# A change to a kernel

A Trainium2 kernel in Tile for eight cores. Each change is traced through the code before it is run; then its result is given, and at the end why.

## The inputs

From the reference program:

~~~python
D_MODEL = 1024
BATCH = 1
SEQ = 1024
DEPTH = 1
HEAD_DIM = 64
D_MIX = D_MODEL
DIFF_HEADS = (3 * D_MIX) // (8 * HEAD_DIM)
DIFF_DV = HEAD_DIM
DIFF_DK = HEAD_DIM // 2
DSA_HEADS = (3 * D_MIX) // (8 * HEAD_DIM)
DSA_DH = HEAD_DIM
DSA_LATENT = 2 * HEAD_DIM
N_IDX_HEADS = 8
D_IDX = 64
DSA_TOPK_MAX = 256
RET_HEADS = D_MIX // HEAD_DIM - DIFF_HEADS - DSA_HEADS
RET_DK = HEAD_DIM
RET_DV = HEAD_DIM
RET_CHUNK = 128
Q_BLOCK = 128
ROPE_BASE = 10000.0
NORM_EPS = 1e-6
NEG = -1e30
IDX_SCALE = (N_IDX_HEADS ** -0.5) * (D_IDX ** -0.5)
IN_SIZES = (
    DIFF_HEADS * 2 * DIFF_DK,
    DIFF_HEADS * 2 * DIFF_DK,
    DIFF_HEADS * DIFF_DV,
    DSA_HEADS * DSA_DH,
    DSA_LATENT,
    N_IDX_HEADS * D_IDX,
    D_IDX,
    N_IDX_HEADS,
    RET_HEADS * RET_DK,
    RET_HEADS * RET_DK,
    RET_HEADS * RET_DV,
    D_MIX,
)
IN_COLS = sum(IN_SIZES)
kernel_name = "hymba_style_diff_dsa_retention_trunk"
_drawn_inputs = setup_float32
def setup_float32(seed: int = 0) -> dict:
    key = jax.random.key(0)
    ks = jax.random.split(key, 11)
    f32 = jnp.float32
    x = jax.random.normal(ks[0], (BATCH, SEQ, D_MODEL), f32)
    attn_norm = 1.0 + 0.02 * jax.random.normal(ks[1], (DEPTH, D_MODEL), f32)
    w_in = jax.random.normal(ks[2], (DEPTH, D_MODEL, IN_COLS), f32) * D_MODEL ** -0.5
    diff_lambda = 0.1 * jax.random.normal(ks[3], (DEPTH, 4, DIFF_DK), f32)
    diff_norm = 1.0 + 0.02 * jax.random.normal(ks[4], (DEPTH, DIFF_DV), f32)
    kv_norm = 1.0 + 0.02 * jax.random.normal(ks[5], (DEPTH, DSA_LATENT), f32)
    w_uk = jax.random.normal(ks[6], (DEPTH, DSA_HEADS, DSA_DH, DSA_LATENT), f32) * DSA_LATENT ** -0.5
    w_uv = jax.random.normal(ks[7], (DEPTH, DSA_HEADS, DSA_LATENT, DSA_DH), f32) * DSA_LATENT ** -0.5
    ret_norm = 1.0 + 0.02 * jax.random.normal(ks[8], (DEPTH, RET_DV), f32)
    w_out = jax.random.normal(ks[9], (DEPTH, D_MIX, D_MODEL), f32) * (D_MIX ** -0.5) * (2 * DEPTH) ** -0.5
    final_norm = 1.0 + 0.02 * jax.random.normal(ks[10], (D_MODEL,), f32)
    return {"x": x, "attn_norm": attn_norm, "w_in": w_in, "diff_lambda": diff_lambda,
            "diff_norm": diff_norm, "kv_norm": kv_norm, "w_uk": w_uk, "w_uv": w_uv,
            "ret_norm": ret_norm, "w_out": w_out, "final_norm": final_norm}
def setup_float32(seed=0):
    import zlib
    import numpy as np
    out = dict(_drawn_inputs(seed))
    spreads = {}
    factors = {'attn_norm': 4.254,
     'diff_lambda': 3.831,
     'diff_norm': 8.0,
     'kv_norm': 8.0,
     'ret_norm': 8.0,
     'final_norm': 2.922}
    for name, (base, spread) in spreads.items():
        noise = np.random.default_rng([zlib.crc32(name.encode()), seed]).standard_normal(out[name].shape)
        drawn = base * np.exp(spread * noise) if base else spread * noise
        out[name] = __import__('jax').numpy.asarray(drawn.astype(out[name].dtype))
    for name, factor in factors.items():
        out[name] = (out[name] * factor).astype(out[name].dtype)
    return out
def setup_inputs():
    return {k: jnp.asarray(v).astype(jnp.bfloat16) for k, v in setup_float32(0).items()}
~~~

## The kernel

This version passes the check below.

~~~python
import math
import ml_dtypes
import numpy as np
import concourse.bass as bass
from concourse import mybir
from concourse.libnrt import PhysicalAddress, get_dma_mask_from_physical, logical_to_physical_core_id
BF = mybir.dt.bfloat16
F32 = mybir.dt.float32
FH = mybir.dt.float16
A = mybir.AluOpType
AF = mybir.ActivationFunctionType
AX = mybir.AxisListType
NB = 16
C_DQ, C_DK, C_DV, C_SQ, C_CKV, C_IQ, C_IK, C_IW = 0, 384, 768, 1152, 1536, 1664, 2176, 2240
C_RQ, C_RK, C_RV, C_G, C_END = 2248, 2504, 2760, 3016, 4040
EPS = 1e-6
NEG = -1e30
def input_shard_spec():
    return {}
def tables():
    S = 1024
    t = np.arange(128)
    j, i = t // NB, t % NB
    inv = 10000.0 ** (-np.arange(32, dtype=np.float64) / 32)
    logg = np.log(1.0 - 2.0 ** (-5.0 - np.arange(4, dtype=np.float64)))
    f = np.zeros((8, 128, 1024 + 512), np.float32)
    b = np.zeros((8, 128, 128 + NB), np.float32)
    key = np.zeros((8, 128), np.int64)
    for c in range(8):
        key[c] = 128 * j + 16 * c + i
    kt = np.arange(128)
    for c in range(8):
        tok = key[c]
        ks = key.reshape(-1)
        f[c, :, :1024] = np.where(ks[None, :] <= tok[:, None], -1e-30 * ks[None, :], NEG)
        ang = tok[:, None].astype(np.float64) * inv[None, :]
        gq = np.exp((tok[:, None] - 512.0) * logg[None, :])
        gk = np.exp((512.0 - tok[:, None]) * logg[None, :]) * 64 ** -0.5
        g = np.concatenate([gq, gk], 1)
        f[c, :, 1024:1280] = (np.cos(ang)[:, None, :] * g[:, :, None]).reshape(128, 256)
        f[c, :, 1280:1536] = (np.sin(ang)[:, None, :] * g[:, :, None]).reshape(128, 256)
        b[c, :, :128] = np.where(kt[None, :] <= 16 * c + i[:, None], 0.0, NEG)
        b[c, :, 128:] = (kt[:, None] <= 16 * c + np.arange(NB)[None, :]).astype(np.float32)
    return f, b.astype(ml_dtypes.bfloat16)
def kernel(tc, ins, outs):
    nc = tc.nc
    V, S, P, T = nc.vector, nc.scalar, nc.gpsimd, nc.tensor
    ALL = [list(range(8))]
    ftab, btab = tables()
    ftab_d = nc.inline_tensor(ftab, name="ftab")
    btab_d = nc.inline_tensor(btab, name="btab")
    ident_d = nc.inline_tensor(np.eye(128, dtype=np.float32), name="ident")
    iot_d = nc.inline_tensor(np.tile(np.arange(8, dtype=np.float32) * 1e30, (128, 1)).astype(np.float32), name="iot")
    import contextlib
    with contextlib.ExitStack() as es:
        sb = es.enter_context(tc.sbuf_pool(name="sb", bufs=1))
        wk = es.enter_context(tc.sbuf_pool(name="wk", bufs=2))
        ps = es.enter_context(tc.psum_pool(name="ps", bufs=2))
        ET = mybir.EngineType
        def t_(shape, dt=F32, name=None, tag=None):
            return sb.tile(shape, dt, name=name, tag=tag or name)
        def mm(shape=(128, 512), dt=F32, name="mm"):
            return ps.tile(list(shape), dt, name=name, tag="mm", bufs=2)
        def acc(shape=(128, 512), dt=F32, name="acc"):
            return ps.tile(list(shape), dt, name=name, tag="acc", bufs=2)
        def s2():
            return ps.tile([128, 2, 512], F32, name="s2", tag="s2", bufs=2)
        ld = nc.sync.dma_start
        xv = ins["x"][0].rearrange("(j r i) d -> r j i d", j=8, r=8, i=NB)
        wv = ins["w_in"][0].rearrange("(k p) c -> p k c", p=128)
        wov = ins["w_out"][0].rearrange("(k p) c -> p k c", p=128)
        def wtile(name, c0, c1):
            return t_([128, 8, c1 - c0], BF, name)
        def wload(w, c0, c1, k0, k1):
            ld(out=w[:, k0:k1, :], in_=wv[:, k0:k1, c0:c1])
        def after(w, dep):
            V.tensor_copy(w, dep)
        ms = es.enter_context(contextlib.ExitStack())
        ms.enter_context(tc.manual_schedule(engines={ET.PE, ET.Activation, ET.DVE, ET.Pool, ET.SP}))
        ik_all = t_([128, 8, 2, 128], BF, "ik_all")
        c1 = tc.collective(replica_groups=ALL, shared_outs=[ik_all[:]], sems=1)
        cc1 = c1.__enter__()
        wA = wtile("wA", C_CKV, C_RQ)
        wload(wA, C_CKV, C_RQ, 0, 2)
        idf = t_([128, 128], F32, "idf")
        ld(out=idf[:], in_=ident_d[:])
        gcol8 = t_([8, 128], BF, "gcol8")
        ld(out=gcol8[:], in_=ins["attn_norm"][0].rearrange("(k p) -> k p", p=128))
        pid = nc.sync.partition_id()
        x_sb = t_([128, 1024], BF, "x_sb")
        ld(out=x_sb[:], in_=xv[bass.ds(pid, 1)].rearrange("r j i d -> (r j) i d"))
        wload(wA, C_CKV, C_RQ, 2, 5)
        wload(wA, C_CKV, C_RQ, 5, 8)
        fc = t_([128, 1536], F32, "fc")
        ld(out=fc[:, 0:1024], in_=ftab_d[bass.ds(pid, 1), :, 0:1024].rearrange("r p c -> (r p) c"))
        wB = wtile("wB", C_DK, C_DV)
        wV = wtile("wV", C_DV, C_SQ)
        ld(out=wB[:], in_=wv[:, :, C_DK:C_DV])
        small = t_([128, 1024 + 64 + 128 + 64 + 128], BF, "small")
        def bload(off, ap, n):
            ld(out=small[:, off:off + n], in_=ap.partition_broadcast(128))
        bload(1088, ins["kv_norm"][0], 128)
        bload(1024, ins["diff_norm"][0], 64)
        bload(1216, ins["ret_norm"][0], 64)
        bload(1280, ins["diff_lambda"][0].rearrange("a b -> (a b)"), 128)
        iot = t_([128, 8], F32, "iot")
        ld(out=iot[:], in_=iot_d[:])
        bc = t_([128, 128 + NB], BF, "bc")
        ld(out=bc[:], in_=btab_d[bass.ds(pid, 1)].rearrange("r p c -> (r p) c"))
        wC = wtile("wC", C_RQ, C_G)
        wD = wtile("wD", C_DQ, C_DK)
        wE = wtile("wE", C_SQ, C_CKV)
        wG = wtile("wG", C_G, C_END)
        wO = t_([128, 8, 1024], BF, "wO")
        wuk = t_([128, 3, 128], BF, "wuk")
        wuv = t_([128, 6, 64], BF, "wuv")
        onesb = t_([128, 128], BF, "onesb")
        V.memset(onesb[:], 1.0)
        warm = t_([128, 512], BF, "warm")
        V.memset(warm[:], 0.0)
        S.activation(warm[0:1, 0:1], onesb[0:1, 0:1], AF.Exp)
        wp = acc()
        for _ in range(11):
            T.matmul(wp[:], onesb[:], warm[:], start=True, stop=True)
        eighth = t_([128, 1], FH, "eighth")
        V.memset(eighth[:], 0.125)
        mT = t_([128, 4, 128], FH, "mT")
        mV = t_([128, 518], FH, "mV")
        mR = t_([128, 2, 128], BF, "mR")
        mW = t_([128, 256], FH, "mW")
        iks = t_([128, 4, 64], BF, "iks")
        rqB = t_([128, 2, 2, 128], BF, "rqB")
        qD = t_([128, 4, 3, 128], FH, "qD")
        nmd = t_([128, 4, 96], BF, "nmd")
        V.memset(mT[96:128, 0:4, :], 1.0)
        V.memset(mV[:, 0:390], 1.0)
        V.memset(iks[:, 3, :], 0.0)
        V.memset(qD[:], 0.0)
        V.memset(rqB[:], 0.0)
        V.memset(nmd[:], 0.0)
        onesf = t_([128, 128], F32, "onesf")
        P.memset(onesf[:], 1.0)
        mhalf = t_([128, 16], F32, "mhalf")
        P.memset(mhalf[:], -0.5)
        epsc = t_([128, 1], F32, "epsc")
        P.memset(epsc[:], EPS)
        NR = 8
        c3 = t_([128, NR], F32, "c3")
        for r in range(NR):
            P.memset(c3[:, r:r + 1], 3.0 ** -(r + 1))
        pTs = [t_([128, 12, 128], FH, f"pT{k}") for k in range(4)]
        P.memset(pTs[3][:, :, 0:NB * 7], 0.0)
        P.memset(pTs[2][:, :, 0:NB * 6], 0.0)
        idb = t_([128, 128], BF, "idb")
        V.tensor_copy(idb[:], idf[:])
        idh = t_([128, 128], FH, "idh")
        V.tensor_copy(idh[:], idf[:])
        def rstd(out, ssq, scale, n):
            P.tensor_scalar(out, ssq, scale, EPS, A.mult, A.add)
            P.tensor_tensor(out, out, mhalf[:, :n], A.pow)
        gt = mm((128, 8), BF, "gt")
        T.transpose(gt[:], gcol8[:], idb[0:8, 0:8])
        gcol = t_([128, 8], F32, "gcol")
        V.tensor_copy(gcol[:], gt[:])
        xt = mm((128, 8, 128), BF, "xt")
        for k in range(8):
            T.transpose(xt[:, k, :], x_sb[:, k * 128:(k + 1) * 128], idb[:])
        for _ in range(9):
            T.matmul(wp[:], onesb[:], warm[:], start=True, stop=True)
        junk = t_([128, 1024], BF, "junk")
        ssq = t_([128, 1], F32, "ssq")
        S.activation(junk[:], x_sb[:], AF.Square, accum_out=ssq[:])
        rs = t_([128, 1], F32, "rs")
        rstd(rs[:], ssq[:], 1.0 / 1024, 1)
        dg = t_([128, 128], F32, "dg")
        P.tensor_scalar(dg[:], idf[:], rs[:], None, A.mult)
        id6 = t_([128, 6, 128], BF, "id6")
        P.tensor_copy(id6[:], idb[:].unsqueeze(1).to_broadcast([128, 6, 128]))
        xg = t_([128, 8, 128], F32, "xg")
        xh = t_([128, 8, 128], BF, "xh")
        xl = t_([128, 8, 128], BF, "xl")
        uT = t_([128, 8, 128], FH, "uT")
        for e in range(2):
            q = slice(4 * e, 4 * e + 4)
            V.tensor_tensor(xg[:, q], xt[:, q], gcol[:, q].unsqueeze(2).to_broadcast([128, 4, 128]), A.mult)
            S.copy(xh[:, q], xg[:, q])
        for e in range(2):
            q = slice(4 * e, 4 * e + 4)
            V.tensor_tensor(xl[:, q], xg[:, q], xh[:, q], A.subtract)
        iq_p = mm()
        ik_p = acc()
        def iproj(o, c0, c1, h, ks):
            for k in ks:
                T.matmul(o[:, :c1 - c0], (xh, xl)[h][:, k, :], wA[:, k, c0 - C_CKV:c1 - C_CKV],
                         start=(h == 0 and k == 0), stop=(h == 1 and k == 7))
        iproj(ik_p, C_IK, C_RQ, 0, range(8))
        iproj(iq_p, C_IQ, C_IK, 0, range(4))
        rb = acc()
        T.matmul(rb[:, :128], onesf[:], dg[:], start=True, stop=True)
        iproj(ik_p, C_IK, C_RQ, 1, range(8))
        iproj(iq_p, C_IQ, C_IK, 0, range(4, 8))
        iproj(iq_p, C_IQ, C_IK, 1, range(2))
        ikf = t_([128, 64], F32, "ikf")
        V.tensor_scalar(ikf[:], ik_p[:, :64], rs[:], None, A.mult)
        ikw = t_([128, 8], F32, "ikw")
        V.tensor_copy(ikw[:], ik_p[:, 64:72])
        V.tensor_copy(iks[:, 0:2, :], ikf[:].unsqueeze(1).to_broadcast([128, 2, 64]))
        V.tensor_tensor(iks[:, 2, :], ikf[:], iks[:, 0, :], A.subtract)
        V.tensor_tensor(uT[:], xg[:], rb[:, :128].unsqueeze(1).to_broadcast([128, 8, 128]), A.mult)
        ikt = acc((128, 2, 128), BF, "ikt")
        for a in range(2):
            T.transpose(ikt[:, a, :], iks[:, 2 * a:2 * a + 2, :].rearrange("p a b -> p (a b)"), idb[:])
        iproj(iq_p, C_IQ, C_IK, 1, range(2, 8))
        ik_mine = t_([128, 2, 128], BF, "ik_mine")
        S.copy(ik_mine[:], ikt[:])
        n1 = cc1.remote_dma_broadcast_einops(ik_all[:].rearrange("p r a t -> p r (a t)"), ik_mine[:].rearrange("p a t -> p (a t)"),
                                             remote_sem=cc1.sems[0], repeat="R p f -> S p R f")
        cc1.wait_inc(cc1.sems[0], n1, acquire=[ik_all[:]])
        c1.__exit__(None, None, None)
        aT = t_([128, 8, 4, 128], FH, "aT", "wA")
        aV = t_([128, 8, 518], FH, "aV")
        c2 = tc.collective(replica_groups=ALL, shared_outs=[aT[:], aV[:]], sems=2)
        P.memset(pTs[1][:, :, 0:NB * 5], 0.0)
        P.memset(pTs[0][:, :, 0:NB * 4], 0.0)
        aw = t_([128, 8], F32, "aw")
        V.tensor_single_scalar(aw[:], ikw[:], -1.0, A.mult)
        V.tensor_tensor(aw[:], aw[:], ikw[:], A.max)
        sg = t_([128, 8], F32, "sg")
        S.activation(sg[:], ikw[:], AF.Sign)
        cbp = t_([128, 1024], BF, "cbp")
        S.mul(cbp[:], fc[:, 0:1024], -2.0)
        iqs = t_([128, 8, 2, 64], BF, "iqs")
        iqv = iq_p[:].rearrange("p (h d) -> p h d", h=8)
        S.copy(iqs[:, :, 0, :], iqv)
        after(wD[0:1, 0, 0:1], iqs[0:1, 0, 0, 0:1])
        V.tensor_tensor(iqs[:, :, 1, :], iqv, iqs[:, :, 0, :], A.subtract)
        ck_p = mm()
        for k in range(8):
            T.matmul(ck_p[:, 0:128], uT[:, k, :], wA[:, k, 0:128], start=(k == 0), stop=(k == 7))
        cc2 = c2.__enter__()
        wload(wD, C_DQ, C_DK, 0, 8)
        dk_p = acc()
        def dk_mm(cks):
            for c, k in cks:
                T.matmul(dk_p[0:96, c * 128:(c + 1) * 128], wB[:, k, c * 96:(c + 1) * 96], uT[:, k, :],
                         start=(k == 0), stop=(k == 7))
        cks = [(c, k) for c in range(4) for k in range(8)]
        dk_mm(cks[:20])
        iqt = acc((128, 8, 128), BF, "iqt")
        for h in range(8):
            T.transpose(iqt[:, h, :], iqs[:, h].rearrange("p a d -> p (a d)"), idb[:])
        iqT = t_([128, 8, 128], BF, "iqT")
        csq = t_([128, 1], F32, "csq")
        S.activation(junk[:, 0:128], ck_p[:, 0:128], AF.Square, accum_out=csq[:])
        crs = t_([128, 1], F32, "crs")
        rstd(crs[:], csq[:], 1.0 / 128, 1)
        for g in range(2):
            S.copy(iqT[:, 4 * g:4 * g + 4], iqt[:, 4 * g:4 * g + 4])
        V.scalar_tensor_tensor(mV[:, 390:518], ck_p[:, 0:128], crs[:], small[:, 1088:1216], A.mult, A.mult)
        dk_mm(cks[20:])
        S.copy(mT[0:96, 0:4, :], dk_p[0:96, :].rearrange("p (c t) -> p c t", c=4))
        r2, r3 = cc2.sems
        n2_ = cc2.remote_dma_broadcast_einops(aT[:].rearrange("p r a t -> p r (a t)"), mT[:].rearrange("p a t -> p (a t)"),
                                              remote_sem=r2, repeat="R p f -> S p R f")
        score = t_([128, 1024], F32, "score")
        rls = t_([128, 1024], F32, "rls")
        sums = {0: score, 1: score, 2: score, 3: score, 4: rls, 5: score, 6: rls}
        heads = [0]
        def head(h):
            heads[0] += 1
            if heads[0] % 3:
                sp = s2()
                sps = [sp[:, 0, :], sp[:, 1, :]]
            else:
                sps = [mm()[:], mm()[:]]
            for g in range(2):
                T.matmul(sps[g], iqT[:, h, :], ik_all[:, g * 4:g * 4 + 4, 0, :], start=True, stop=False)
                T.matmul(sps[g], iqT[:, h, :], ik_all[:, g * 4:g * 4 + 4, 1, :], start=False, stop=True)
            rl = rls if h == 7 else wk.tile([128, 1024], F32, name="rl")
            if heads[0] % 3:
                S.activation(rl[:], sp[:].rearrange("p a b -> p (a b)"), AF.Relu, scale=aw[:, h:h + 1])
            else:
                for g in range(2):
                    S.activation(rl[:, g * 512:(g + 1) * 512], sps[g], AF.Relu, scale=aw[:, h:h + 1])
            if h == 7:
                P.tensor_scalar(rls[:], rls[:], sg[:, 7:8], None, A.mult)
            else:
                o = sums[h]
                V.scalar_tensor_tensor(o[:], rl[:], sg[:, h:h + 1], fc[:, 0:1024] if h == 0 else o[:], A.mult, A.add)
        def pafter(w, dep):
            P.tensor_copy(w, dep)
        pafter(wV[0:1, 0, 0:1], iqT[0:1, 0, 0:1])
        pafter(wC[0:1, 0, 0:1], iqT[0:1, 0, 0:1])
        ld(out=wV[:], in_=wv[:, :, C_DV:C_SQ])
        wload(wC, C_RQ, C_G, 0, 4)
        wload(wC, C_RQ, C_G, 4, 8)
        ld(out=fc[:, 1024:1536], in_=ftab_d[bass.ds(pid, 1), :, 1024:1536].rearrange("r p c -> (r p) c"))
        dq_p = acc()
        def dq_mm(cks):
            for c, k in cks:
                T.matmul(dq_p[0:96, c * 128:(c + 1) * 128], wD[:, k, c * 96:(c + 1) * 96], uT[:, k, :],
                         start=(k == 0), stop=(k == 7))
        for h in (0, 1, 7, 2, 3, 4, 5, 6):
            head(h)
        dq_mm(cks)
        dv_p = mm()
        for k in range(8):
            T.matmul(dv_p[:, 0:384], uT[:, k, :], wV[:, k, :], start=(k == 0), stop=(k == 7))
        kA = t_([128, 3, 8, 8, NB], FH, "kA", "wB")
        kA3 = t_([128, 1, 8, 8, NB], FH, "kA3", "xh")
        kR = t_([128, 2, 8, 8, NB], BF, "kR")
        def reorder(dst, src):
            P.tensor_copy(dst, src.rearrange("p r (j i) -> p j r i", j=8))
        cc2.wait_inc(r2, n2_, acquire=[aT[:]])
        for c in range(4):
            reorder(kA[:, c] if c < 3 else kA3[:, 0], aT[:, :, c, :])
        for a in range(3):
            S.mul(qD[a * 32:a * 32 + 32, :, a, :], dq_p[a * 32:a * 32 + 32, :].rearrange("p (c t) -> p c t", c=4), 32 ** -0.5)
        S.copy(mV[:, 0:390].rearrange("p (h e) -> p h e", h=6)[:, :, 0:64], dv_p[:, 0:384].rearrange("p (h e) -> p h e", h=6))
        n3_ = cc2.remote_dma_broadcast_einops(aV[:], mV[:], remote_sem=r3, repeat="R (j i) f -> S (R i) j f",
                                              sizes={"j": 8, "i": NB})
        mx = t_([128, 1], F32, "mx")
        V.tensor_tensor_reduce(score[:], score[:], rls[:], 1.0, -1e37, A.add, A.max, mx[:])
        lo = t_([128, 1], F32, "lo")
        jf = junk
        jb = t_([128, 1024], BF, "jb", "xl")
        V.tensor_tensor_reduce(jf[:], score[:], cbp[:], 1.0, 1e30, A.add, A.min, lo[:])
        def kT(c, j, p1=128):
            if c == 4:
                return cT[:, j, :]
            k, c = (kA, c) if c < 3 else (kA3, 0) if c == 3 else (kR, c - 5)
            return k[0:p1, c, j].rearrange("p r i -> p (r i)")
        rng = t_([128, 1], F32, "rng")
        P.tensor_tensor(rng[:], mx[:], lo[:], A.subtract)
        stp = t_([128, NR], F32, "stp")
        P.tensor_scalar(stp[:], c3[:], rng[:], None, A.mult)
        nst = t_([128, NR], F32, "nst")
        P.tensor_single_scalar(nst[:], stp[:], -1.0, A.mult)
        cc2.wait_inc(r3, n3_, acquire=[aV[:]])
        c2.__exit__(None, None, None)
        aR = t_([128, 8, 2, 128], BF, "aR", "xg")
        aW = t_([128, 8, 256], FH, "aW")
        co3 = tc.collective(replica_groups=ALL, shared_outs=[aR[:], aW[:]], sems=2)
        cc3 = co3.__enter__()
        pafter(wG[0:1, 0, 0:1], mV[0:1, 0:1])
        pafter(wG[0:1, 0, 512:513], mV[0:1, 0:1])
        pafter(wE[0:1, 0, 0:1], mV[0:1, 0:1])
        for g in range(2):
            ld(out=wG[:, :, 512 * g:512 * g + 512], in_=wv[:, :, C_G + 512 * g:C_G + 512 * g + 512])
        wload(wE, C_SQ, C_CKV, 0, 8)
        ld(out=wuk[:], in_=ins["w_uk"][0].rearrange("(c p) d r -> (p d) c r", p=2))
        ld(out=wuv[:], in_=ins["w_uv"][0].rearrange("h r d -> r h d"))
        cnt = t_([128, 1], F32, "cnt")
        an = t_([128, 1], F32, "an")
        n2 = t_([128, 1], F32, "n2")
        mm_ = t_([128, 1], F32, "mm_")
        base = t_([128, 2], F32, "base")
        t1 = t_([128, 1], F32, "t1")
        m3 = t_([128, 2], F32, "m3")
        V.tensor_single_scalar(m3[:, 0:1], mx[:], 2.0 / 3, A.mult)
        V.tensor_single_scalar(m3[:, 1:2], mx[:], 1.0 / 3, A.mult)
        V.scalar_tensor_tensor(n2[:], lo[:], -1.0 / 3, m3[:, 0:1], A.mult, A.subtract)
        V.scalar_tensor_tensor(t1[:], lo[:], 2.0 / 3, m3[:, 1:2], A.mult, A.add)
        def probes(r):
            S.activation(jf[:], score[:], AF.Sign, bias=n2[:], accum_out=an[:])
            V.tensor_scalar(jb[:], score[:], t1[:], None, A.is_ge, A.add, accum_out=cnt[:])
            V.scalar_tensor_tensor(base[:, 0:1], stp[:, r:r + 1], -2.0 / 3 if r < NR - 1 else -1.25, t1[:], A.mult, A.add)
            V.scalar_tensor_tensor(base[:, 1:2], stp[:, r:r + 1], 1.0 / 3 if r < NR - 1 else 1.25, t1[:], A.mult, A.subtract)
        def narrow(r):
            V.tensor_single_scalar(an[:], an[:], -512.0, A.is_ge)
            V.scalar_tensor_tensor(mm_[:], cnt[:], 256.0, an[:], A.is_ge, A.add)
            V.scalar_tensor_tensor(n2[:], mm_[:], nst[:, r:r + 1], base[:, 1:2], A.mult, A.add)
            V.scalar_tensor_tensor(t1[:], mm_[:], stp[:, r:r + 1], base[:, 0:1], A.mult, A.add)
        acd = t_([128, 12, 128], BF, "acd")
        def diff_scores(j, pr, p1):
            n = 128 - NB * j
            sp = s2()
            for b in range(2):
                c = 2 * pr + b
                T.matmul(sp[:, b, 0:3 * n], kT(c, j, p1), qD[0:p1, c, :, NB * j:128], start=True, stop=False)
                T.matmul(sp[:, b, 0:3 * n].rearrange("p (a t) -> p a t", a=3)[:, :, 0:NB], bc[:, 0:128],
                         id6[:, 0:3, NB * j:NB * j + NB], start=False, stop=True)
            return sp[:, :, 0:3 * n].rearrange("p b (a t) -> p b a t", a=3)
        def diff_max(j, pr, direct=False):
            sv = diff_scores(j, pr, 96)
            dst = acd[:, 6 * pr:6 * pr + 6, NB * j:128].rearrange("p (b a) t -> p b a t", b=2)
            if j == 0:
                S.copy(dst, sv)
            elif direct:
                todo.append((dst, sv))
            else:
                tv = wk.tile([128, 2, 3, 128 - NB * j], BF, name="tv", bufs=4)
                S.copy(tv[:], sv)
                todo.append((dst, tv[:]))
        todo = []
        def fold():
            dst, tv = todo.pop(0)
            V.tensor_tensor(dst, tv, dst, A.max)
        do = [None, None]
        def diff_exp(j, pr):
            pT = pTs[j % 4]
            if do[pr] is None:
                do[pr] = acc()
            sv = diff_scores(j, pr, 128)
            S.activation(pT[:, 6 * pr:6 * pr + 6, NB * j:128].rearrange("p (b a) t -> p b a t", b=2), sv, AF.Exp)
        def busy(n):
            for _ in range(n):
                T.matmul(do[0][:, 390:512], onesb[:], warm[:, 0:122], start=False, stop=False, skip_group_check=True)
        def diff_pv(j, pr):
            pT = pTs[j % 4]
            for m in range(6):
                h = 3 * pr + m // 2
                T.matmul(do[pr][:, m * 65:(m + 1) * 65], pT[:, 6 * pr + m, :], aV[:, j, h * 65:h * 65 + 65],
                         start=(j == 7 and m == 0), stop=(j == 0), skip_group_check=True)
        rT = t_([128, 8, 4, 128], BF, "rT", "wC")
        rps = {}
        def ret_mm(j):
            n = 128 - NB * j
            rp = rps[j] = mm()
            for c in range(2):
                T.matmul(rp[:, c * 2 * n:(c + 1) * 2 * n], kT(5 + c, j), rqB[:, c, :, NB * j:128], start=True, stop=True)
        def ret_ev(j, dve):
            n = 128 - NB * j
            (V.tensor_copy if dve else S.copy)(rT[:, j, :, NB * j:128], rps[j][:, 0:4 * n].rearrange("p (h t) -> p h t", h=4))
            dgv = rT[:, j, :, NB * j:NB * j + NB]
            P.tensor_tensor(dgv, dgv, bc[:, 128:].unsqueeze(1).to_broadcast([128, 4, NB]), A.mult)
        sqT = t_([128, 3, 128], FH, "sqT")
        qlT = t_([128, 6, 128], FH, "qlT")
        cT = t_([128, 8, 128], FH, "cT", "iqs")
        gts = t_([128, 1024], F32, "gts")
        y = t_([128, 1024], FH, "y")
        yT = t_([128, 8, 128], FH, "yT", "iqT")
        gps = [None, None]
        def gate_mm(g, ks=range(8)):
            if ks[0] == 0:
                gps[g] = acc() if g else mm()
            for k in ks:
                T.matmul(gps[g][:], uT[:, k, :], wG[:, k, g * 512:(g + 1) * 512], start=(k == 0), stop=(k == 7))
        gate_th = t_([128, 512], F32, "gate_th", "cbp")
        def gate_act(g):
            gv = gts[:, g * 512:(g + 1) * 512]
            S.activation(gate_th[:], gps[g][:], AF.Tanh, scale=0.5)
            S.copy(gv, gps[g][:])
            P.tensor_tensor(gate_th[:], gate_th[:], gv, A.mult)
            P.tensor_tensor(gv, gate_th[:], gv, A.add)
        def head_norm(o, n, gate, dst, i):
            sq2 = t_([128, n, 64], F32, f"sq2{i}")
            ss = t_([128, n], F32, f"ss{i}")
            P.tensor_tensor(sq2[:], o, o, A.mult)
            def red():
                V.tensor_reduce(ss[:], sq2[:], AX.X, A.add)
            def fin():
                rstd(ss[:], ss[:], 1.0 / 64, n)
                P.tensor_tensor(sq2[:], o, gate, A.mult)
                P.tensor_tensor(dst, sq2[:], ss[:].unsqueeze(2).to_broadcast([128, n, 64]), A.mult)
            return red, fin
        nv = t_([128, 2, 64], F32, "nv")
        lv = small[:, 1280:1408].rearrange("p (a b d) -> p a b d", a=2, b=2)
        lp = t_([128, 2, 32], F32, "lp")
        ls = t_([128, 2], F32, "ls")
        nlam = t_([128, 1], F32, "nlam")
        P.tensor_single_scalar(nv[:, 0, :], small[:, 1024:1088], 0.5 * 0.8, A.mult)
        P.tensor_single_scalar(nv[:, 1, :], small[:, 1216:1280], 0.5, A.mult)
        P.tensor_tensor(lp[:], lv[:, :, 0], lv[:, :, 1], A.mult)
        rqk = t_([128, 8, 2, 32], F32, "rqk")
        cosT = fc[:, 1024:1280].rearrange("p (h d) -> p h d", h=8)
        sinT = fc[:, 1280:1536].rearrange("p (h d) -> p h d", h=8)
        ro = t_([128, 8, 2, 32], BF, "ro")
        rof = ro[:].rearrange("p h a d -> p (h a d)")
        ra = t_([128, 8, 32], F32, "ra")
        rb1 = t_([128, 8, 32], F32, "rb1")
        ra2 = t_([128, 8, 32], F32, "ra2")
        rb2 = t_([128, 8, 32], F32, "rb2")
        def rotate(q):
            P.tensor_tensor(ra[:, q], rqk[:, q, 0], cosT[:, q], A.mult)
            P.tensor_tensor(rb1[:, q], rqk[:, q, 1], sinT[:, q], A.mult)
            P.tensor_tensor(ro[:, q, 0], ra[:, q], rb1[:, q], A.subtract)
            P.tensor_tensor(ra2[:, q], rqk[:, q, 0], sinT[:, q], A.mult)
            P.tensor_tensor(rb2[:, q], rqk[:, q, 1], cosT[:, q], A.mult)
            P.tensor_tensor(ro[:, q, 1], ra2[:, q], rb2[:, q], A.add)
        sqp = [None]
        def sq_mm():
            sq_p = sqp[0] = mm()
            for c in range(3):
                for k in range(8):
                    T.matmul(sq_p[:, c * 128:(c + 1) * 128], wE[:, k, c * 128:(c + 1) * 128], uT[:, k, :],
                             start=(k == 0), stop=(k == 7))
        qlp = []
        def ql_mm():
            for g in range(2):
                ql_p = mm()
                qlp.append(ql_p)
                for m in range(3):
                    h = 2 * m + g
                    p0 = (h % 2) * 64
                    T.matmul(ql_p[:, m * 128:(m + 1) * 128], wuk[p0:p0 + 64, h // 2, :], sqT[p0:p0 + 64, h // 2, :],
                             start=True, stop=True)
        def ql_ev():
            for g in range(2):
                V.tensor_single_scalar(qlT[:, g:6:2, :], qlp[g][:, 0:384].rearrange("p (h t) -> p h t", h=3), 64 ** -0.5, A.mult)
        units = [(j, pr) for j in range(8) for pr in range(2)]
        pos = [0]
        def maxes(n, direct=False):
            for j, pr in units[pos[0]:pos[0] + n]:
                diff_max(j, pr, direct)
            pos[0] += n
        def folds(n):
            for _ in range(n):
                fold()
        eu = [(j, pr) for pr in range(2) for j in range(7, -1, -1)]
        epos = [0, 0]
        def exps(n):
            for _ in range(n):
                if epos[0] < 16:
                    diff_exp(*eu[epos[0]])
                    epos[0] += 1
                while epos[1] < epos[0] - 2:
                    diff_pv(*eu[epos[1]])
                    epos[1] += 1
        def pvs():
            while epos[1] < epos[0]:
                diff_pv(*eu[epos[1]])
                epos[1] += 1
        maxes(2)
        probes(0)
        def rqk_mm(h):
            rqk_p = mm()
            for k in range(8):
                T.matmul(rqk_p[:, 0:256], uT[:, k, :], wC[:, k, h * 256:h * 256 + 256],
                         start=(k == 0), stop=(k == 7))
            S.copy(rqk[:, 4 * h:4 * h + 4], rqk_p[:, 0:256].rearrange("p (h a d) -> p h a d", h=4, a=2))
        maxes(1, True)
        maxes(1)
        rqk_mm(1)
        rotate(slice(4, 8))
        maxes(1, True)
        folds(3)
        maxes(1)
        rv_p = mm()
        for k in range(8):
            T.matmul(rv_p[:, 0:256], uT[:, k, :], wC[:, k, 512:768], start=(k == 0), stop=(k == 7))
        narrow(0)
        probes(1)
        maxes(2)
        S.copy(mW[:], rv_p[:, 0:256])
        maxes(1, True)
        folds(4)
        maxes(1)
        rt = mm((128, 2, 128), BF, "rt")
        for c in range(2):
            T.transpose(rt[:, c, :], rof[:, 256 + c * 128:384 + c * 128], idb[:])
        S.copy(mR[:], rt[:])
        rqk_mm(0)
        maxes(1)
        r4, r5 = cc3.sems
        n4 = cc3.remote_dma_broadcast_einops(aR[:].rearrange("p r a t -> p r (a t)"), mR[:].rearrange("p a t -> p (a t)"),
                                             remote_sem=r4, repeat="R p f -> S p R f")
        n5 = cc3.remote_dma_broadcast_einops(aW[:], mW[:], remote_sem=r5, repeat="R (j i) f -> S (R i) j f",
                                             sizes={"j": 8, "i": NB})
        for g in range(2):
            pafter(wO[0:1, 4 * g, 0:1], mR[0:1, 0, 0:1])
            ld(out=wO[:, 4 * g:4 * g + 4, :], in_=wov[:, 4 * g:4 * g + 4, :])
        bload(0, ins["final_norm"][:], 1024)
        rotate(slice(0, 4))
        narrow(1)
        probes(2)
        maxes(2)
        ct = mm((128, 8, 128), FH, "ct")
        gate_mm(0, range(3))
        maxes(3)
        folds(len(todo))
        for j in range(8):
            T.transpose(ct[:, j, :], aV[:, j, 390:518], idh[:])
        narrow(2)
        at = ps.tile([128, 12, 128], BF, name="at", tag="s2", bufs=2)
        for m in range(12):
            T.transpose(at[:, m, :], acd[:, m, :], idb[:])
        cc3.wait_inc(r4, n4, acquire=[aR[:]])
        cc3.wait_inc(r5, n5, acquire=[aW[:]])
        co3.__exit__(None, None, None)
        for c in range(2):
            reorder(kR[:, c], aR[:, :, c, :])
        probes(3)
        S.copy(cT[:], ct[:])
        V.tensor_reduce(nmd[:, :, 0:67:33], at[:].rearrange("p (c a) t -> p c a t", c=4), AX.X, A.max, negate=True)
        rt2 = ps.tile([128, 2, 128], BF, name="rt2", tag="s2", bufs=2)
        for c in range(2):
            T.transpose(rt2[:, c, :], rof[:, c * 128:c * 128 + 128], idb[:])
        gate_mm(0, range(3, 8))
        for a in range(2):
            S.copy(rqB[a * 64:a * 64 + 64, :, a, :], rt2[a * 64:a * 64 + 64, :, :])
        gate_act(0)
        narrow(3)
        probes(4)
        for pr in range(2):
            np_ = s2()
            for b in range(2):
                c = 2 * pr + b
                for a in range(3):
                    T.matmul(np_[96:128, b, a * 128:(a + 1) * 128], nmd[:, c, a * 32:(a + 1) * 32], idb[:], start=True, stop=True)
            S.copy(qD[96:128, 2 * pr:2 * pr + 2, :, :], np_[96:128, :, 0:384].rearrange("p b (a t) -> p b a t", a=3))
        sq_mm()
        V.tensor_reduce(ls[:], lp[:], AX.X, A.add)
        ga = gts[:, 0:384].rearrange("p (h d) -> p h d", h=6)
        gb = gts[:, 384:768].rearrange("p (h d) -> p h d", h=6)
        gc = gts[:, 768:1024].rearrange("p (h d) -> p h d", h=4)
        for j in range(1, 8):
            P.memset(rT[:, j, :, 0:NB * j], 0.0)
        oa = t_([128, 8, 1024], BF, "oa", "wG")
        def oa_zero(n):
            for _ in range(n):
                P.memset(oa[:, oaz[0], :], 0.0)
                oaz[0] += 1
        oaz = [0]
        oa_zero(4)
        gate_mm(1, range(4))
        narrow(4)
        probes(5)
        exps(2)
        S.copy(sqT[:], sqp[0][:, 0:384].rearrange("p (c t) -> p c t", c=3))
        exps(2)
        ql_mm()
        S.activation(ls[:], ls[:], AF.Exp)
        P.tensor_tensor(nlam[:], ls[:, 1:2], ls[:, 0:1], A.subtract)
        P.tensor_single_scalar(nlam[:], nlam[:], -(0.8 - 0.6 * math.exp(0.0)), A.add)
        gate_mm(1, range(4, 8))
        narrow(5)
        probes(6)
        ql_ev()
        exps(2)
        busy(6)
        ret_mm(0)
        ret_mm(1)
        S.activation(gate_th[:], gps[1][:], AF.Tanh, scale=0.5)
        narrow(6)
        probes(7)
        ret_ev(0, True)
        exps(2)
        busy(4)
        ret_mm(2)
        S.copy(gts[:, 512:1024], gps[1][:])
        P.tensor_tensor(gate_th[:], gate_th[:], gts[:, 512:1024], A.mult)
        P.tensor_tensor(gts[:, 512:1024], gate_th[:], gts[:, 512:1024], A.add)
        P.tensor_tensor(gc, gc, nv[:, 1:2, :].to_broadcast([128, 4, 64]), A.mult)
        P.tensor_tensor(ga, ga, nv[:, 0:1, :].to_broadcast([128, 6, 64]), A.mult)
        oa_zero(2)
        narrow(7)
        lo = t1
        exps(2)
        busy(8)
        ret_ev(1, False)
        ret_ev(2, False)
        ret_mm(3)
        ret_mm(4)
        S.activation(jf[:], score[:], AF.Sign, bias=n2[:], accum_out=an[:])
        z = t_([128, 1024], F32, "z", "ik_all")
        V.tensor_scalar(z[:], score[:], lo[:], 3 * NEG, A.is_lt, A.mult)
        V.tensor_tensor(z[:], z[:], score[:], A.subtract)
        exps(2)
        busy(8)
        ret_ev(3, False)
        ret_ev(4, False)
        exps(1)
        ret_mm(5)
        ret_mm(6)
        z8 = t_([128, 8], F32, "z8")
        V.max(z8[:], z[:])
        e_ = t_([128, 1], F32, "e_")
        V.tensor_scalar(e_[:], an[:], 0.5e30, 256.5e30, A.mult, A.add)
        e2 = t_([128, 1], F32, "e2")
        V.tensor_single_scalar(e2[:], e_[:], 0.5e30, A.max)
        few = t_([128, 1], F32, "few")
        V.tensor_scalar(few[:], e_[:], -0.25e30, -1e29, A.is_lt, A.mult)
        pen = t_([128, 8], F32, "pen")
        V.scalar_tensor_tensor(pen[:], iot[:], e2[:], z8[:], A.subtract, A.max)
        nthr = t_([128, 1], F32, "nthr")
        V.tensor_reduce(nthr[:], pen[:], AX.X, A.min)
        thr = t_([128, 1], F32, "thr")
        V.scalar_tensor_tensor(thr[:], nthr[:], -1.0, few[:], A.mult, A.add)
        maskb = t_([128, 8, 8, NB], BF, "maskb", "rqk")
        for js in (slice(0, 2), slice(2, 8)):
            V.tensor_scalar(maskb[:, js], score[:].rearrange("p (r j i) -> p j r i", r=8, j=8)[:, js], thr[:], NEG, A.is_lt, A.mult)
        exps(2)
        ret_ev(5, True)
        ret_ev(6, True)
        ret_mm(7)
        ret_ev(7, True)
        exps(1)
        acs = t_([128, 6, 128], BF, "acs", "acd")
        scA = t_([128, 2496], F32, "scA", "wA")
        scB = t_([128, 960], F32, "scB", "wD")
        sc = []
        o = 0
        for j in range(8):
            if j == 4:
                o = 0
            n = 6 * (128 - NB * j)
            sc.append((scA if j < 4 else scB)[:, o:o + n].rearrange("p (h t) -> p h t", h=6))
            o += n
        def dsa_max(j):
            n = 128 - NB * j
            sp = s2()
            mk = maskb[:, j].rearrange("p r i -> p (r i)")
            for b in range(2):
                o = sp[:, b, 0:3 * n]
                T.matmul(o, kT(4, j), qlT[:, 3 * b:3 * b + 3, NB * j:128], start=True, stop=False)
                T.matmul(o, mk, id6[:, 0:3, NB * j:128], start=False, stop=True)
            sv = sp[:, :, 0:3 * n].rearrange("p b (a t) -> p b a t", a=3)
            S.copy(sc[j].rearrange("p (b a) t -> p b a t", b=2), sv)
            dv = acs[:, :, NB * j:128]
            if j == 0:
                S.copy(acs[:, :, 0:NB], sc[0][:, :, 0:NB])
            else:
                V.tensor_tensor(dv, sc[j], sc[0][:, :, NB:128] if j == 1 else dv, A.max)
        rd = t_([128, 2, 6], F32, "rd")
        od = t_([128, 6, 64], F32, "od")
        dt1 = t_([128, 2, 6, 64], F32, "dt1", "wE")
        def divide(pr):
            dov = do[pr][:, 0:390].rearrange("p (m e) -> p m e", e=65)
            V.reciprocal(rd[:, pr], dov[:, :, 64])
            rdo = rd[:, pr].rearrange("p (h c) -> p h c", c=2)[:, :, 1]
            V.tensor_scalar(rdo, rdo, nlam[:], None, A.mult)
            def rest():
                V.tensor_tensor(dt1[:, pr], dov[:, :, 0:64], rd[:, pr].unsqueeze(2).to_broadcast([128, 6, 64]), A.mult)
            return rest
        divide(0)()
        dsa_max(0)
        dsa_max(1)
        ro_p = mm()
        for j in range(8):
            for h in range(4):
                T.matmul(ro_p[:, h * 64:(h + 1) * 64], rT[:, j, h, :], aW[:, j, h * 64:(h + 1) * 64],
                         start=(j == 0 and h == 0), stop=(j == 7), skip_group_check=True)
        orr = t_([128, 4, 64], F32, "orr")
        S.copy(orr[:], ro_p[:, 0:256].rearrange("p (h d) -> p h d", h=4))
        na = head_norm(orr[:], 4, gc, y[:, 768:1024].rearrange("p (h d) -> p h d", h=4), 0)
        pvs()
        divide(1)()
        dsa_max(2)
        dtv = dt1[:].rearrange("p b (h c) d -> p (b h) c d", c=2)
        dsa_max(3)
        P.tensor_tensor(od[:], dtv[:, :, 0], dtv[:, :, 1], A.add)
        nb = head_norm(od[:], 6, ga, y[:, 0:384].rearrange("p (h d) -> p h d", h=6), 1)
        for j, q0 in ((5, 64), (7, 96)):
            P.memset(pTs[j % 4][:, 6:12, q0:NB * j], 0.0)
        na[0]()
        na[1]()
        for j in range(4, 8):
            dsa_max(j)
        op = [acc(), acc()]
        def oproj(ks, last=False):
            for g in range(2):
                for k in ks:
                    T.matmul(op[g][:], yT[:, k, :], wO[:, k, g * 512:(g + 1) * 512], start=False, stop=(last and k == ks[-1]))
        for _ in range(4):
            T.matmul(op[0][:], onesb[:], warm[:], start=True, stop=True)
        at2 = [None, None]
        nms = t_([128, 6], BF, "nms")
        mb = s2()
        for b in range(2):
            at2[b] = mm((128, 3, 128), BF, "at2")
            for m in range(3):
                T.transpose(at2[b][:, m, :], acs[:, 3 * b + m, :], idb[:])
        nb[0]()
        nb[1]()
        oa_zero(2)
        yt = mm((128, 2, 128), FH, "yt")
        for b in range(2):
            h3 = slice(3 * b, 3 * b + 3)
            V.tensor_reduce(nms[:, h3], at2[b][:], AX.X, A.max, negate=True)
            for h in range(3):
                T.matmul(mb[:, b, h * 128:h * 128 + 128], nms[:, 3 * b + h:3 * b + h + 1].to_broadcast([128, 128]), idb[:],
                         start=True, stop=True)
        for k in range(2):
            T.transpose(yt[:, k, :], y[:, (6 + k) * 128:(7 + k) * 128], idh[:])
        for g in range(2):
            T.matmul(op[g][:], idb[:], x_sb[:, g * 512:(g + 1) * 512], start=True, stop=False)
        S.copy(yT[:, 6:8, :], yt[:])
        oproj((6,))
        yt = mm((128, 3, 128), FH, "yt")
        ol = s2()
        lr = mm((128, 8))
        def dsa_exp(j):
            mv = mb[:, :, 0:384].rearrange("p b (a t) -> p b a t", a=3)[:, :, :, NB * j:128]
            pT = pTs[j % 4][:, 6 * (j // 4):6 * (j // 4) + 6, NB * j:128]
            if j < 2:
                for b in range(2):
                    h3 = slice(3 * b, 3 * b + 3)
                    V.tensor_tensor(sc[j][:, h3], sc[j][:, h3], mv[:, b], A.add)
                    S.activation(pT[:, h3], sc[j][:, h3], AF.Exp)
            else:
                sv = sc[j].rearrange("p (b a) t -> p b a t", b=2)
                V.tensor_tensor(sv, sv, mv, A.add)
                S.activation(pT, sc[j], AF.Exp)
        def dsa_pv(j, parts=(0, 1)):
            pT = pTs[j % 4][:, 6 * (j // 4):6 * (j // 4) + 6]
            if 0 in parts:
                for b in range(2):
                    T.matmul(ol[:, b, 0:384].rearrange("p (a t) -> p a t", a=3)[:, :, NB * j:128], aV[:, j, 390:518],
                             pT[:, 3 * b:3 * b + 3, NB * j:128], start=(j == 0), stop=(j == 7), skip_group_check=True)
            if 1 in parts:
                q0 = (0, 0, 0, 0, 64, 64, 96, 96)[j]
                for h in range(6):
                    T.matmul(lr[q0:128, h:h + 1], pT[:, h, q0:128], eighth[:], start=(j == 0 and h == 0), stop=(j == 7),
                             skip_group_check=True)
        c4 = tc.collective(replica_groups=ALL, shared_outs=[oa[:]], sems=7)
        cc4 = c4.__enter__()
        dsa_exp(0)
        dsa_exp(1)
        dsa_pv(0)
        dsa_exp(2)
        dsa_pv(1)
        oproj((7,))
        dsa_exp(3)
        dsa_pv(2)
        dsa_exp(4)
        dsa_pv(3)
        for k in range(3):
            T.transpose(yt[:, k, :], y[:, k * 128:(k + 1) * 128], idh[:])
        dsa_exp(5)
        dsa_pv(4)
        dsa_exp(6)
        dsa_pv(5)
        dsa_exp(7)
        V.tensor_copy(yT[:, 0:3, :], yt[:])
        dsa_pv(6, (0,))
        dsa_pv(7, (0,))
        dsa_pv(6, (1,))
        dsa_pv(7, (1,))
        oproj((0,))
        olT = t_([128, 6, 128], FH, "olT")
        S.mul(olT[:, 0:3], ol[:, 0, 0:384].rearrange("p (a t) -> p a t", a=3), 0.0625)
        S.mul(olT[:, 3:6], ol[:, 1, 0:384].rearrange("p (a t) -> p a t", a=3), 0.0625)
        S.activation(junk[0:1, 0:1], onesb[0:1, 0:1], AF.Sqrt)
        rl = t_([128, 6], F32, "rl_")
        V.reciprocal(rl[:], lr[:, 0:6])
        V.tensor_tensor(gb, gb, rl[:].unsqueeze(2).to_broadcast([128, 6, 64]), A.mult)
        ob = mm()
        for h in range(6):
            T.matmul(ob[:, h * 64:h * 64 + 64], olT[:, h, :], wuv[:, h, :], start=True, stop=True, skip_group_check=True)
        yd = y[:, 384:768].rearrange("p (h d) -> p h d", h=6)
        obv = ob[:, 0:384].rearrange("p (h d) -> p h d", h=6)
        for hs in (slice(0, 2), slice(2, 6)):
            V.tensor_tensor(yd[:, hs], obv[:, hs], gb[:, hs], A.mult)
        oproj((1, 2))
        for i, n in ((3, 1), (4, 2)):
            yt3 = mm((128, n, 128), FH, "yt3")
            for k in range(n):
                T.transpose(yt3[:, k, :], y[:, (i + k) * 128:(i + k + 1) * 128], idh[:])
            S.copy(yT[:, i:i + n, :], yt3[:])
        oproj((3,))
        oproj((4, 5), True)
        fsq = t_([128, 3], F32, "fsq")
        hn = t_([128, 512], F32, "hn", "score")
        om = t_([128, 1024], BF, "om", "xh")
        frs = t_([128, 1], F32, "frs")
        for g in range(2):
            S.activation(junk[:, g * 512:(g + 1) * 512], op[g][:], AF.Square, accum_out=fsq[:, g:g + 1])
        V.tensor_scalar(fsq[:, 2:3], fsq[:, 0:1], 1.0 / 1024, EPS, A.mult, A.add)
        V.tensor_tensor(hn[:], op[0][:], small[:, 0:512], A.mult)
        S.activation(frs[:], fsq[:, 1:2], AF.Sqrt, bias=fsq[:, 2:3], scale=1.0 / 1024)
        V.reciprocal(frs[:], frs[:])
        S.mul(om[:, 0:512], hn[:], frs[:])
        V.scalar_tensor_tensor(om[:, 512:1024], op[1][:], frs[:], small[:, 512:1024], A.mult, A.mult)
        ov = outs[0][0].rearrange("(j r i) d -> r j i d", j=8, r=8, i=NB)
        ms.close()
        for arm in tc.SwitchCoreId([ET.Pool]):
            rank = arm.logical % 8
            def at(logical):
                return logical_to_physical_core_id(logical, arm.node_id_4, trn_type="TRN2")
            def some(mask):
                on = [e for e in range(16) if mask >> e & 1]
                on = on[:8] if rank % 2 == 0 else on[-8:]
                return sum(1 << e for e in on)
            me, to = at(arm.logical), at(arm.logical - rank)
            pt = PhysicalAddress.from_phys(to, node_id=arm.node_id_4)
            if rank:
                for r in range(7):
                    cc4.remote_sem_update(cc4.sems[r], pid=arm.pa.pnc, routing_id=arm.pa.rid,
                                          dma_engine_mask=some(get_dma_mask_from_physical(me, me)))
                cc4.remote_dma(oa[:, rank, :], om[:], remote_sem=cc4.sems[rank - 1], pid=pt.pnc,
                               routing_id=pt.rid, dma_engine_mask=some(get_dma_mask_from_physical(me, to)))
            else:
                cc4.wait_entry_barrier(synchronizes=[oa[:]])
        nc.scalar.dma_start(out=ov[0], in_=om[:])
        for r in range(1, 8):
            cc4.wait_inc(cc4.sems[r - 1], 8, acquire=[oa[:, r, :]])
        c4.__exit__(None, None, None)
        for r in range(1, 8):
            ld(out=ov[r], in_=oa[:, r, :])
~~~

## The check

Each version is built for the chip and then run in the instruction-level simulator with its race detector on. The run must end, and the outputs must be finite and agree with the reference within bounds. A version can fail by a data race, a semaphore race, a deadlock, NaN or inf, wrong values, a read of memory that it has not written, or a refusal by the build. The simulator fills memory that was never written with NaN and refuses most reads of bytes that still belong to an earlier tile. Tile gives a tile its slot at its first write; tiles of one tag take their slots in the order in which the code first writes them, while other ready work may be reordered; a deadlock over slots is found when the kernel is built. The race detector takes semaphore waits and drains, with what follows from them, as order. Queue order serves between TensorE's matmuls and transposes, except in the row-tile case below; on another engine it does not order a compute instruction's write after an earlier compute instruction's read, whatever the distance. It also counts as data races, when nothing orders them, two engines on one PSUM bank and 32-partition quadrant, reads included; two matmuls from different row tiles of one tiling mode into one bank and quadrant; and two Pool instructions in which different Q7 cores both read or both write the same 16 partitions, the cores being counted from each operand's start partition. A wait on an engine's compute instruction covers its earlier compute instructions. Most reads of SBUF or PSUM bytes last written under another tensor's name are refused, padding included.

## Change 1, to the kernel above

~~~diff
--- before.py
+++ after.py
@@ -854,37 +854,43 @@
         hn = t_([128, 512], F32, "hn", "score")
         om = t_([128, 1024], BF, "om", "xh")
         frs = t_([128, 1], F32, "frs")
-        for g in range(2):
-            S.activation(junk[:, g * 512:(g + 1) * 512], op[g][:], AF.Square, accum_out=fsq[:, g:g + 1])
-        V.tensor_scalar(fsq[:, 2:3], fsq[:, 0:1], 1.0 / 1024, EPS, A.mult, A.add)
-        V.tensor_tensor(hn[:], op[0][:], small[:, 0:512], A.mult)
+        hsq = t_([128, 512], BF, "hsq")
+        S.activation(junk[:, 0:512], op[0][:], AF.Square, accum_out=fsq[:, 0:1])
+        V.tensor_tensor_reduce(hsq[:], op[1][:], op[1][:], 1.0, 0.0, A.mult, A.add, fsq[:, 1:2])
+        P.tensor_scalar(fsq[:, 2:3], fsq[:, 0:1], 1.0 / 1024, EPS, A.mult, A.add)
+        P.tensor_tensor(hn[:], op[0][:], small[:, 0:512], A.mult)
         S.activation(frs[:], fsq[:, 1:2], AF.Sqrt, bias=fsq[:, 2:3], scale=1.0 / 1024)
         V.reciprocal(frs[:], frs[:])
+        V.scalar_tensor_tensor(om[:, 512:1024], op[1][:], frs[:], small[:, 512:1024], A.mult, A.mult)
         S.mul(om[:, 0:512], hn[:], frs[:])
-        V.scalar_tensor_tensor(om[:, 512:1024], op[1][:], frs[:], small[:, 512:1024], A.mult, A.mult)
         ov = outs[0][0].rearrange("(j r i) d -> r j i d", j=8, r=8, i=NB)
         ms.close()
         for arm in tc.SwitchCoreId([ET.Pool]):
             rank = arm.logical % 8
             def at(logical):
                 return logical_to_physical_core_id(logical, arm.node_id_4, trn_type="TRN2")
-            def some(mask):
+            def some(mask, half=rank % 2):
                 on = [e for e in range(16) if mask >> e & 1]
-                on = on[:8] if rank % 2 == 0 else on[-8:]
+                on = on[-8:] if half else on[:8]
                 return sum(1 << e for e in on)
             me, to = at(arm.logical), at(arm.logical - rank)
             pt = PhysicalAddress.from_phys(to, node_id=arm.node_id_4)
             if rank:
-                for r in range(7):
+                for r in (0, 0, 1, 2, 3, 4, 5, 6):
                     cc4.remote_sem_update(cc4.sems[r], pid=arm.pa.pnc, routing_id=arm.pa.rid,
                                           dma_engine_mask=some(get_dma_mask_from_physical(me, me)))
+            if rank == 1:
+                for h in range(2):
+                    cc4.remote_dma(oa[64 * h:64 * h + 64, rank, :], om[64 * h:64 * h + 64, :], remote_sem=cc4.sems[0], pid=pt.pnc,
+                                   routing_id=pt.rid, dma_engine_mask=some(get_dma_mask_from_physical(me, to), h))
+            elif rank:
                 cc4.remote_dma(oa[:, rank, :], om[:], remote_sem=cc4.sems[rank - 1], pid=pt.pnc,
                                routing_id=pt.rid, dma_engine_mask=some(get_dma_mask_from_physical(me, to)))
             else:
                 cc4.wait_entry_barrier(synchronizes=[oa[:]])
         nc.scalar.dma_start(out=ov[0], in_=om[:])
         for r in range(1, 8):
-            cc4.wait_inc(cc4.sems[r - 1], 8, acquire=[oa[:, r, :]])
+            cc4.wait_inc(cc4.sems[r - 1], 8 if r > 1 else 16, acquire=[oa[:, r, :]])
         c4.__exit__(None, None, None)
         for r in range(1, 8):
             ld(out=ov[r], in_=oa[:, r, :])
~~~

### Trace

1. The diff, hunk by hunk.
- New tile `hsq`, [128, 512] BF, own tag in pool `sb`.
- The loop of two ScalarE squares becomes one ScalarE square of `op[0]` (to `junk[:, 0:512]`, `fsq[:, 0:1]`) and one VectorE `tensor_tensor_reduce` on `op[1]` twice (to `hsq`, `fsq[:, 1:2]`).
- `fsq[:, 2:3]` moves from `V.tensor_scalar` to `P.tensor_scalar`.
- `hn` moves from `V.tensor_tensor` to `P.tensor_tensor`, with inputs `op[0][:]` and `small[:, 0:512]`.
- The `om[:, 512:1024]` write is traced before the `om[:, 0:512]` one.
- `some` gains the parameter `half=rank % 2`.
- Nonzero ranks send eight own updates, `sems[0]` twice.
- Rank 1 sends two 64-partition DMAs instead of one.
- The wait on `sems[0]` rises from 8 to 16.

2. `hsq` space. The tile is 512 × 2 = 1024 bytes per partition, under a new tag. The total cannot be formed reliably from here and the growth is small, so no sum is made. Its only access is the write by the reduce; nothing reads it, so no unwritten read arises there.

3. The ScalarE square. `S.activation(junk[:, 0:512], op[0][:], AF.Square, accum_out=fsq[:, 0:1])` is the g = 0 trip of the old loop: `g * 512` is 0 and the end is 512. It has one PSUM input, an SBUF output and an fp32 accumulator. Columns 512 to 1023 of `junk` are no longer written here, and no later line reads `junk`. Identical to the first old trip.

4. The VectorE reduce. `V.tensor_tensor_reduce(hsq[:], op[1][:], op[1][:], 1.0, 0.0, A.mult, A.add, fsq[:, 1:2])`. Where does `op[1]` live? `op = [acc(), acc()]`, and `acc` calls `ps.tile(...)`, where `ps` is `es.enter_context(tc.psum_pool(name="ps", bufs=2))`. Both tensor inputs are therefore PSUM. The Trainium skill's PSUM page says that a VectorE instruction may take at most one tensor input from PSUM, and that with two the second is read as zeros with no error reported. On the chip the product would be zero and `fsq[:, 1:2]` would be 0, so the sum of squares would lack the second half of the columns. The mean square would be about half, and `frs` about 1.4 times too large. That is a real fault, of wrong values or of a refusal, depending on whether the builder checks it; the printed lines do not show which. Contrast: the other two-source VectorE uses in the kernel take one PSUM operand, for example `V.tensor_tensor(yd[:, hs], obv[:, hs], gb[:, hs], A.mult)`, where `gb` is a view of the SBUF tile `gts`.

5. `P.tensor_scalar(fsq[:, 2:3], fsq[:, 0:1], 1.0 / 1024, EPS, A.mult, A.add)`. Is it legal for Pool? Both operands are SBUF [128, 1] fp32 slices, and `rstd` issues the same form, `P.tensor_scalar(out, ssq, scale, EPS, A.mult, A.add)`. `fsq[:, 0:1]` is written by the ScalarE square before it. The `Sqrt` activation reads `fsq[:, 2:3]` as bias and `fsq[:, 1:2]` as input, both of which have a writer; Tile derives those cross-engine waits from the accesses. Legal in memory and engine.

6. `P.tensor_tensor(hn[:], op[0][:], small[:, 0:512], A.mult)`. Which memory does each operand use? `hn` is `t_([128, 512], F32, "hn", "score")`, SBUF. `small` is SBUF, and its columns 0 to 511 are filled by `bload(0, ins["final_norm"][:], 1024)`. `op[0]` is an `acc()` tile of the PSUM pool, as step 4 found. `P` is bound by `V, S, P, T = nc.vector, nc.scalar, nc.gpsimd, nc.tensor`, so this is a GpSimd instruction explicitly bound to that engine, with a PSUM input. It is not an `nc.any` operation, so no rerouting to another engine applies. The PSUM page states that GpSimd cannot touch PSUM at all, and that any GpSimd op with a PSUM operand fails the compiler back end's verifier with "GPSIMD Instructions cannot access PSUM". Can the line be skipped? It sits at the top level of the kernel function, before `ms.close()`, under no condition, and `hn` is consumed by `S.mul(om[:, 0:512], hn[:], frs[:])`. It is issued once on every build.

7. Other Pool lines were scanned for a PSUM operand, in case such a form already appears in the passing code. `gate_act` first does `S.copy(gv, gps[g][:])` and only then `P.tensor_tensor(gate_th[:], gate_th[:], gv, A.mult)`, on SBUF. `head_norm` receives `orr` and `od`, both from `t_`, and `orr` is first filled by `S.copy(orr[:], ro_p...)`. The `rotate` operands are `rqk`, `fc` and SBUF scratch. Every printed Pool operation before the change works on SBUF, so the new line is the only one of its kind.

8. The swap of the two `om` writes. `om[:, 512:1024]` on VectorE reads `op[1]`, `frs` and `small`; `om[:, 0:512]` on ScalarE reads `hn` and `frs`. The columns are disjoint, and both follow `V.reciprocal(frs[:], frs[:])`. The order between them carries no data.

9. `some`. For the default call, `half` is `rank % 2`: even ranks give 0 and `on[:8]`, odd ranks give 1 and `on[-8:]`. That equals the old expression for ranks 0, 1 and 7. For rank 1 with h = 0 the first eight engines of the mask are taken, with h = 1 the last eight. How many engines the mask holds is not printed, but the old code already relied on eight per call to meet 8.

10. Semaphore counts. On rank 3, `for r in (0, 0, 1, 2, 3, 4, 5, 6)` raises `sems[0]` twice and the others once. At 8 per update, `sems[0]` reaches 16 and `sems[1]` to `sems[6]` reach 8. The waits ask `8 if r > 1 else 16`, so r = 1 asks 16 on `sems[0]`, and r = 7 asks 8 on `sems[6]`. On rank 0, `sems[0]` receives 8 from `oa[0:64, 1, :]` and 8 from `oa[64:128, 1, :]`, reaching 16 only when both have landed; a rank such as 5 adds 8 to `sems[4]`. The counts agree on every core. The acquire `oa[:, 1, :]` matches the union of the two halves.

11. Weighing. The collective hunks balance. Step 4 holds a fault that silicon would show as wrong values. Step 6 holds one that is met before any instruction runs: a GpSimd read of PSUM, unconditional, which by the PSUM page the back end's verifier rejects. It comes first on every schedule, since a build that refuses leaves nothing to simulate. The forecast is that the build refuses the kernel at the `hn` line, with the doubled PSUM input of the reduce as a second ground.

Verdict before the run: the build refuses it (chance of passing: 2 in 100).

### Result

The version was refused by the build.

~~~text
AssertionError: custom_op TENSOR_TENSOR_REDUCE: in0 and in1 are both PSUM; copy one to SBUF first
~~~

## Trying a fix

Step 4 found this fault: in TENSOR_TENSOR_REDUCE, in0 and in1 are both `op[1][:]`, PSUM. A repair that keeps the reduce must supply one SBUF factor. The forbidden GpSimd read of `op[0]` in step 6 is the related memory fault; VectorE can take that product.

~~~diff
--- before.py
+++ after.py
@@ -855,9 +855,10 @@
         om = t_([128, 1024], BF, "om", "xh")
         frs = t_([128, 1], F32, "frs")
-        hsq = t_([128, 512], BF, "hsq")
+        hsq = t_([128, 512], F32, "hsq", "rls")
+        V.tensor_copy(hsq[:], op[1][:])
         S.activation(junk[:, 0:512], op[0][:], AF.Square, accum_out=fsq[:, 0:1])
-        V.tensor_tensor_reduce(hsq[:], op[1][:], op[1][:], 1.0, 0.0, A.mult, A.add, fsq[:, 1:2])
+        V.tensor_tensor_reduce(hsq[:], hsq[:], op[1][:], 1.0, 0.0, A.mult, A.add, fsq[:, 1:2])
         P.tensor_scalar(fsq[:, 2:3], fsq[:, 0:1], 1.0 / 1024, EPS, A.mult, A.add)
-        P.tensor_tensor(hn[:], op[0][:], small[:, 0:512], A.mult)
+        V.tensor_tensor(hn[:], op[0][:], small[:, 0:512], A.mult)
         S.activation(frs[:], fsq[:, 1:2], AF.Sqrt, bias=fsq[:, 2:3], scale=1.0 / 1024)
         V.reciprocal(frs[:], frs[:])
~~~

The reduce now has one SBUF and one PSUM input, and no Pool line reads PSUM. `hsq` in float32 keeps the squares exact enough, and tag `rls` adds no space, since `hsq` is smaller than the `rls` tile; `rls` was last read when `score` was completed, so its slot is free. What remains is the untried pair `A.mult`, `A.add` in the reduce, and the two half sends of rank 1, whose counts agree at 16. Passing is likely. Chance of passing: 77 in 100.

The patched version passed the check.

The run confirms that the build takes a reduce with one PSUM input and that this version passes in the simulator; it was not run on a chip. The patch cures the fault. It adds a VectorE copy and gives up Pool's part in `hn`; a ScalarE copy of `op[0]` to SBUF before the Pool product would have kept that. The tag `rls` and the half sends were not tested alone.

## Why change 1 failed

A VectorE instruction may take at most one tensor input from PSUM; the Trainium skill's PSUM page says so, and for this reduce the build enforces it. Before the change, ScalarE squared each half from a single PSUM input, and `hn` was a VectorE product with one PSUM input. For the Pool form of `hn`, the same page's rule is that GpSimd cannot access PSUM; no run shows its refusal.

On a chip. The build refuses this version, so no program exists and nothing reaches a chip.

The trace in hindsight. The forecast was right, but its leading cause was not the one that stopped the build: step 11 expects a refusal "at the `hn` line", while the message names the reduce, which step 4 had found and step 11 kept as "a second ground". The reduce also precedes the `hn` line in the code.

Step 4 is false in "the other two-source VectorE uses in the kernel take one PSUM operand": `V.tensor_tensor(xl[:, q], xg[:, q], xh[:, q], A.subtract)` takes none.

The result settles step 4's doubt whether the builder checks two PSUM inputs. Step 6's Pool read of PSUM is a second fault by the PSUM page; the patched version does not have it. Step 9's eight engines per call rested on lines that are not printed. The patched version passes with the two half sends and the 16-count wait of step 10, and with the Pool line of step 5.

To carry over. When a square moves from a one-input ScalarE activation to a two-input VectorE operation, check the memory of both inputs: one PSUM tile passed twice counts as two PSUM tensor inputs, and a VectorE instruction may take at most one. The build is seen here to refuse this for `tensor_tensor_reduce`; no run here shows what it does with other VectorE instructions.
